# A change to a kernel

A Trainium2 kernel in Tile. Each change is traced through the code before it is run; then its result is given, and at the end why.

## The inputs

From the reference program:

~~~python
D_MODEL = 1024
BATCH = 1
SEQ = 1024
DEPTH = 1
D_MIX = D_MODEL
D_GM = D_MIX // 4
D_RG = D_MIX // 2
D_FT = D_MIX - D_GM - D_RG
GM_HEADS = 4
GM_HEAD_DIM = D_GM // GM_HEADS
GM_CHUNK = 128
RG_HEADS = 8
RG_HEAD_DIM = D_RG // RG_HEADS
RG_CONV = 4
RG_CONV_LEFT = 2
RG_C = 8.0
FT_GROUPS = 4
FT_GROUP_DIM = D_FT // FT_GROUPS
D_FF = 4 * D_MODEL
D_IN = 2 * D_GM + 2 * D_RG + D_FT
SPLITS = (D_GM, 2 * D_GM, 2 * D_GM + D_RG, 2 * D_GM + 2 * D_RG)
EPS = 1e-6
kernel_name = "hybrid_gmlp_rglru_fnet_encoder"
_drawn_inputs = setup_inputs
def setup_inputs(seed: int = 0) -> dict:
    key = jax.random.key(seed)
    ks = jax.random.split(key, 26)
    f32 = jnp.float32
    def nrm(k, shape, scale):
        return jax.random.normal(k, shape, f32) * scale
    def gain(k, shape):
        return 1.0 + 0.05 * jax.random.normal(k, shape, f32)
    u = jax.random.uniform(ks[17], (DEPTH, 2, RG_HEADS, RG_HEAD_DIM), f32, minval=0.9, maxval=0.999)
    a_base = u ** (1.0 / RG_C)
    rg_lam = jnp.log(a_base) - jnp.log1p(-a_base)
    return {
        "x": nrm(ks[0], (BATCH, SEQ, D_MODEL), 1.0),
        "c": nrm(ks[1], (BATCH, D_MODEL), 1.0),
        "w_ada": nrm(ks[2], (DEPTH, D_MODEL, 6 * D_MODEL), 0.5 * D_MODEL ** -0.5),
        "b_ada": nrm(ks[3], (DEPTH, 6 * D_MODEL), 0.01),
        "g_pre_mix": gain(ks[4], (DEPTH, D_MODEL)),
        "g_post_mix": gain(ks[5], (DEPTH, D_MODEL)),
        "w_in": nrm(ks[6], (DEPTH, D_MODEL, D_IN), D_MODEL ** -0.5),
        "gm_ln_g": gain(ks[7], (DEPTH, D_GM)),
        "gm_ln_b": nrm(ks[8], (DEPTH, D_GM), 0.01),
        "gm_w_s": nrm(ks[9], (DEPTH, GM_HEADS, GM_CHUNK, GM_CHUNK), GM_CHUNK ** -0.5),
        "gm_b_s": gain(ks[10], (DEPTH, GM_HEADS, GM_CHUNK)),
        "rg_conv_w": nrm(ks[11], (DEPTH, RG_CONV, D_RG), RG_CONV ** -0.5),
        "rg_conv_b": nrm(ks[12], (DEPTH, D_RG), 0.01),
        "rg_w_a": nrm(ks[13], (DEPTH, 2, RG_HEADS, RG_HEAD_DIM, RG_HEAD_DIM), RG_HEAD_DIM ** -0.5),
        "rg_b_a": nrm(ks[14], (DEPTH, 2, RG_HEADS, RG_HEAD_DIM), 0.01),
        "rg_w_x": nrm(ks[15], (DEPTH, 2, RG_HEADS, RG_HEAD_DIM, RG_HEAD_DIM), RG_HEAD_DIM ** -0.5),
        "rg_b_x": nrm(ks[16], (DEPTH, 2, RG_HEADS, RG_HEAD_DIM), 0.01),
        "rg_lam": rg_lam,
        "ft_w": nrm(ks[18], (DEPTH, FT_GROUPS, FT_GROUP_DIM, FT_GROUP_DIM), FT_GROUP_DIM ** -0.5),
        "ft_b": nrm(ks[19], (DEPTH, FT_GROUPS, FT_GROUP_DIM), 0.01),
        "g_mix_out": gain(ks[20], (DEPTH, D_MIX)),
        "w_out": nrm(ks[21], (DEPTH, D_MIX, D_MODEL), D_MIX ** -0.5),
        "g_pre_ff": gain(ks[22], (DEPTH, D_MODEL)),
        "g_post_ff": gain(ks[23], (DEPTH, D_MODEL)),
        "w_ff1": nrm(ks[24], (DEPTH, D_MODEL, D_FF), D_MODEL ** -0.5),
        "w_ff2": nrm(ks[25], (DEPTH, D_FF, D_MODEL), D_FF ** -0.5),
    }
def setup_inputs(seed=0):
    import zlib
    import numpy as np
    out = dict(_drawn_inputs(seed))
    spreads = {}
    factors = {'b_ada': 3.545,
     'g_pre_mix': 3.517,
     'g_post_mix': 3.531,
     'gm_ln_g': 33.548,
     'gm_ln_b': 64.0,
     'gm_b_s': 33.654,
     'rg_conv_b': 8.0,
     'rg_b_a': 64.0,
     'rg_b_x': 63.607,
     'ft_b': 39.466,
     'g_mix_out': 3.935,
     'g_pre_ff': 3.621,
     'g_post_ff': 3.984}
    for name, (base, spread) in spreads.items():
        noise = np.random.default_rng([zlib.crc32(name.encode()), seed]).standard_normal(out[name].shape)
        drawn = base * np.exp(spread * noise) if base else spread * noise
        out[name] = __import__('jax').numpy.asarray(drawn.astype(out[name].dtype))
    for name, factor in factors.items():
        out[name] = (out[name] * factor).astype(out[name].dtype)
    return out
~~~

## The kernel

This version passes the check below. Parts that the changes do not touch are left out, as marked.

~~~python
from contextlib import nullcontext
import concourse.bass as bass
import concourse.tile as tile
from concourse import mybir
from concourse._compat import with_exitstack
F32 = mybir.dt.float32
F32R = mybir.dt.float32r
AF = mybir.ActivationFunctionType
ALU = mybir.AluOpType
PSUM = bass.MemoryType.PSUM
MUL, ADD, SUB = ALU.mult, ALU.add, ALU.subtract
WARM = (1, 1, 2)
XL = 1
WP = ()
WF = True
CG = 8
FILL = False
D = 1024
S = 1024
DFF = 4096
NK = 8
EPS = 1e-6
HALF = ((0, 512), (512, 1024))
PV = {}
_n = 0
for _name, _w in (("b_ada", 48), ("g_pre_mix", 8), ("g_post_mix", 8), ("g_pre_ff", 8), ("g_post_ff", 8),
                  ("g_mix_out", 8), ("conv_w", 16), ("conv_b", 4), ("b_a", 8), ("b_x", 8), ("lam", 8),
                  ("ft_b", 2), ("ln_g", 2), ("ln_b", 2)):
    PV[_name] = (_n, _w)
    _n += _w
NPV = _n
@with_exitstack
def trunk(ctx, tc, xT, c, pv, ident, w_ada, w_k, w_in, w_v, gates, k1, k2, k3, gmft, w_out, w_ff1, w_ff2, out):
    nc = tc.nc
    const = ctx.enter_context(tc.tile_pool(name="const", bufs=1))
    pool = ctx.enter_context(tc.tile_pool(name="pool", bufs=21))
    psum = ctx.enter_context(tc.tile_pool(name="psum", bufs=8, space=PSUM))
    dram = ctx.enter_context(tc.tile_pool(name="dram", bufs=1, space=bass.MemoryType.DRAM))
    V, A, G, T = nc.vector, nc.scalar, nc.gpsimd, nc.tensor
    def tt(name, dt=F32, n=1024):
        return pool.tile([128, n], dt, tag="t", name=name)
    def th(name, dt=F32, n=512):
        return pool.tile([128, n], dt, tag="h", name=name, bufs=8)
    def pb(name="pb"):
        return psum.tile([128, 512], F32, tag="b", name=name)
    def pa(name="pa"):
        return [pb(name), pb(name)]
    def act2(out, ps, func, **kw):
        for h, (a, b) in enumerate(HALF):
            A.activation(out=out[:, a:b], in_=ps[h], func=func, **kw)
    def ctile(name, n, dt=F32, bufs=1):
        return const.tile([128, n], dt, name=name, tag=name, bufs=bufs)
    pvt = ctile("pvt", NPV)
    idt = ctile("idt", 128)
    ones = ctile("ones", 128)
    eps = ctile("eps", 1)
    mod = ctile("mod", 48)
    ab = ctile("ab", 56)
    sp = ctile("sp", 64)
    HL = const.tile([128, 8, 2, 1024], F32R, name="HL", tag="HL")
    big = const.tile([128, 8, 1024], F32, name="big", tag="big")
    x1d = dram.tile([8, 128, 1024], F32, name="x1d", tag="x1d")
    a1, b1, a2, b2, g1, g2, bp1 = (ab[:, i * 8:i * 8 + 8] for i in range(7))
    def col(name, i, n=1):
        a = PV[name][0] + i
        return pvt[:, a:a + n]
    clock = [0.0]
    tasks = []
    busy = [False]
    class Task:
        def __init__(self, gen, delay):
            self.gen, self.at, self.done = gen, clock[0] + delay, False
            tasks.append(self)
        def step(self):
            busy[0] = True
            try:
                self.at = clock[0] + (next(self.gen) or 0.0)
            except StopIteration:
                self.done = True
                tasks.remove(self)
            busy[0] = False
    def spawn(gen, delay=0.0):
        return Task(gen, delay)
    def pump():
        if busy[0]:
            return
        n = 0
        while n < 64:
            due = [t for t in tasks if t.at <= clock[0]]
            if not due:
                return
            min(due, key=lambda t: t.at).step()
            n += 1
    def join(*ts):
        for t in ts:
            while not t.done:
                t.step()
    pe = [None]
    def behind():
        return tc.issue_after(pe[0]) if pe[0] is not None else nullcontext()
    def mm(o, w, x, start, stop, more=False):
        pe[0] = T.matmul(o, w, x, start=start, stop=stop, skip_group_check=more).ins
        n = 1
        for d in o.shape[1:]:
            n *= d
        clock[0] += n / 2400.0 * (4 if w.dtype == F32 else 1)
    def mm3(outs, wh, wl, xs, start, stop, more=False):
        n = len(outs)
        for i in range(n):
            mm(outs[i], wh, xs[i][0], start, False, more)
        for i in range(n):
            mm(outs[i], wh, xs[i][1], False, False, more)
        for i in range(n):
            mm(outs[i], wl, xs[i][0], False, stop, more)
        pump()
    ld = [None]
    def load(src, n=1024, name="raw", tag="r"):
        r = pool.tile([128, n], F32, tag=tag, name=name, bufs={"r": 4}.get(tag))
        ld[0] = nc.sync.dma_start(out=r, in_=src).ins
        return r
    def split(src, n=1024, hi=None, lo=None, eng=None):
        hi = tt("hi", F32R, n) if hi is None else hi
        lo = tt("lo", F32R, n) if lo is None else lo
        A.copy(hi, src)
        (eng or V).tensor_tensor(out=lo, in0=src, in1=hi, op=SUB)
        return hi, lo
    wlist = []
    for m in (0, 1, 4, 5):
        wlist.append((("in", m), w_in[m], G))
    for i in range(2):
        wlist.append((("v", i), w_v[i], G))
    for m in (6, 7):
        wlist.append((("in", m), w_in[m], G))
    KO = (6, 7, 0, 1, 2, 3, 4, 5)
    for k in KO:
        wlist.append((("out", k), w_out[k], G))
    for f in range(4):
        wlist.append((("1", f), w_ff1[f], V))
    for b in (0, 1):
        for f in (2 * b, 2 * b + 1):
            wlist.append((("2", f), w_ff2[f], V))
    for f in (30, 31):
        wlist.append((("2", f), w_ff2[f], V))
    windex = {key: i for i, (key, _, _) in enumerate(wlist)}
    wtile, wpos = {}, [0]
    def prep_to(i):
        while wpos[0] <= min(i, len(wlist) - 1):
            key, src, eng = wlist[wpos[0]]
            wtile[key] = split(load(src, tag="r"), eng=eng)
            wpos[0] += 1
    def want(key, ahead=2):
        prep_to(windex[key] + ahead)
        return wtile[key]
    def hx(k, a, b):
        return HL[:, k, 0, a:b], HL[:, k, 1, a:b]
    def rstd(ss, n, dst, w=512, rs=None, warm=(0, 0)):
        c = w // 128
        rs = dst if rs is None else rs
        with behind():
            for i in range(warm[0]):
                mm(dst, zero[:, 0:128], cond[:, 0:512], i == 0, False)
            for i in range(c):
                mm(rs[:, i:i + 1], ss[:, i * 128:(i + 1) * 128], ones[:, 0:1], True, True)
            for i in range(warm[0], warm[0] + warm[1]):
                mm(dst, zero[:, 0:128], cond[:, 0:512], i == 0, False)
        sd = ctile("sd", 8, bufs=4)
        dg = th("dg")
        A.activation(out=sd[:, 0:c], in_=rs[:, 0:c], func=AF.Sqrt, scale=1.0 / n, bias=eps)
        with vafter():
            V.reciprocal(sd[:, 4:4 + c], sd[:, 0:c])
        dgi = V.tensor_tensor(out=dg[:, 0:w].rearrange("p (i j) -> p i j", i=c),
                              in0=idt.unsqueeze(1).to_broadcast([128, c, 128]),
                              in1=sd[:, 4:4 + c].unsqueeze(2).to_broadcast([128, c, 128]), op=MUL)
        vlast[0] = dgi.ins if vlast[0] is not None else None
        yield 2.6
        with behind():
            mm(dst[:, 0:w], ones, dg[:, 0:w], sum(warm) == 0, True)
    vlast = [None]
    def vnext(inst):
        vlast[0] = inst.ins
        return inst
    def vafter():
        return tc.issue_after(vlast[0]) if vlast[0] is not None else nullcontext()
    def run(gen):
        for _ in gen:
            pass
    crow = pool.tile([1, 1024], F32, tag="t", name="crow")
    nc.sync.dma_start(out=crow, in_=c)
    nc.sync.dma_start(out=pvt, in_=pv)
    G.memset(ones, 1.0)
    zero = th("zero")
    G.memset(zero, 0.0)
    def load_x(hh, m):
        a, b = HALF[hh]
        nc.sync.dma_start(out=big[:, m:m + 2, a:b], in_=xT[m:m + 2, :, a:b].rearrange("m p s -> p m s"))
    for m in range(0, 8, 2):
        load_x(0, m)
        if m == 0:
            nc.sync.dma_start(out=idt, in_=ident)
    cond = tt("cond")
    cps = pa("cb")
    for h, (a, b) in enumerate(HALF):
        mm(cps[h], ones[0:1, :], crow[:, a:b], True, True)
        th0 = A.activation(out=cond[:, a:b], in_=cps[h], func=AF.Tanh, scale=0.5)
        V.scalar_tensor_tensor(out=cond[:, a:b], in0=cond[:, a:b], scalar=1.0, in1=cps[h], op0=ADD, op1=MUL)
    ssl, ssa = [None], [None]
    def xsum(hh, m, ss, eng):
        a, b = HALF[hh]
        for k in (m, m + 1):
            if k == 0:
                A.activation(out=ss, in_=big[:, k, a:b], func=AF.Square)
                continue
            sq = th("sq")
            ssa[0] = A.activation(out=sq, in_=big[:, k, a:b], func=AF.Square).ins
            ssl[0] = eng.tensor_tensor(out=ss, in0=ss, in1=sq, op=ADD).ins
    wr, ar, wka, wkb = {}, {}, {}, {}
    def stage_load(k):
        if k > 0 and WF:
            wr[k] = load(w_k[k], 768, "wkr", "r")
        ar[k] = (load(w_ada[8 + k], tag="t"), load(w_ada[k], tag="t"))
        if k == 0 or not WF:
            wr[k] = load(w_k[k], 768, "wkr", "r")
    def dot_a(k, r1):
        V.scalar_tensor_tensor(out=r1, in0=r1, scalar=0.5, in1=cond, op0=MUL, op1=MUL,
                               accum_out=mod[:, 8 + k:9 + k])
        vnext(V.scalar_tensor_tensor(out=a1[:, k:k + 1], in0=mod[:, 8 + k:9 + k], scalar=bp1[:, k:k + 1],
                                     in1=col("g_pre_mix", k), op0=ADD, op1=MUL))
    def dot_b(k, r0):
        if k > 0:
            G.tensor_tensor(out=r0, in0=r0, in1=cond, op=MUL)
            A.activation(out=r0, in_=r0, func=AF.Copy, scale=0.5, accum_out=mod[:, k:k + 1])
        else:
            V.scalar_tensor_tensor(out=r0, in0=r0, scalar=0.5, in1=cond, op0=MUL, op1=MUL, accum_out=mod[:, 0:1])
        vnext(V.tensor_scalar(out=b1[:, k:k + 1], in0=mod[:, k:k + 1], scalar1=col("b_ada", k), scalar2=None, op0=ADD))
    def stage_w(k):
        WKE = G if k in WP else V
        raw = wr.pop(k)
        if k % 2 == 0:
            wka[k // 2] = tt("wka", F32R)
        wa, wb = wka[k // 2], tt("wkb", F32R)
        o = (k % 2) * 512
        split(raw[:, 0:256], 256, wa[:, o:o + 256], wa[:, o + 256:o + 512])
        split(raw[:, 256:768], 512, wb[:, 0:512], wb[:, 512:1024], WKE)
        wkb[k] = wb
    def stage_mod(k):
        r1, r0 = ar.pop(k)
        dot_a(k, r1)
        stage_w(k)
        dot_b(k, r0)
        vlast[0] = None
    hv = []
    def stage_h(k, hh, rx):
        a, b = HALF[hh]
        xk = big[:, k, a:b]
        hv.append(V.scalar_tensor_tensor(out=xk, in0=xk, scalar=a1[:, k:k + 1], in1=rx[hh], op0=MUL, op1=MUL).ins)
        A.activation(out=HL[:, k, 0, a:b], in_=xk, func=AF.Identity, bias=b1[:, k:k + 1])
        V.scalar_tensor_tensor(out=HL[:, k, 1, a:b], in0=xk, scalar=b1[:, k:k + 1], in1=HL[:, k, 0, a:b],
                               op0=ADD, op1=SUB)
    def kw(k, m):
        if m < 2:
            o = (k % 2) * 512 + m * 128
            return wka[k // 2][:, o:o + 128], wka[k // 2][:, o + 256:o + 384]
        o = (m - 2) * 128
        return wkb[k][:, o:o + 128], wkb[k][:, o + 512:o + 640]
    def stage_mm(k, hh, ps, ms):
        for m in ms:
            mm3([ps[m]], *kw(k, m), [hx(k, *HALF[hh])], k == 0 and not (m == 0 and hh == 0 and WARM[2] > 0), k == 7)
    stage_load(0)
    stage_load(1)
    rx = pa("rx")
    ss0 = th("ss")
    for m in range(0, 8, 2):
        xsum(0, m, ss0, V)
    with tc.issue_after(ssa[0]):
        A.activation(out=eps, in_=zero[:, 0:1], func=AF.Sqrt)
    G.tensor_scalar(out=eps, in0=eps, scalar1=0.0, scalar2=EPS, op0=MUL, op1=ADD)
    V.tensor_scalar(out=bp1, in0=col("b_ada", 8, 8), scalar1=1.0, scalar2=None, op0=ADD)
    r1, r0 = ar.pop(0)
    with tc.issue_after(ssl[0]):
        dot_a(0, r1)
    run(rstd(ss0, D, rx[0], rs=pb("rs"), warm=WARM[0:2]))
    ps = [pb("zk%d" % i) for i in range(6)]
    for i in range(WARM[2]):
        mm(ps[0], zero[:, 0:128], cond[:, 0:512], i == 0, False)
    with vafter():
        dot_b(0, r0)
    with vafter():
        stage_h(0, 0, rx)
    vlast[0] = None
    stage_w(0)
    stage_load(2)
    stage_mod(1)
    vlast[0] = None
    ss1 = th("ss")
    def evac_z(m, ps, hh, eng):
        a, b = HALF[hh]
        src = ps[m]
        if eng is A:
            A.copy(big[:, 2 + m, a:b], src)
        else:
            V.tensor_copy(big[:, 2 + m, a:b], src)
    for k in range(8):
        stage_mm(k, 0, ps, range(6))
        if k + 1 < 8:
            stage_h(k + 1, 0, rx)
        if k + 3 < 8:
            stage_load(k + 3)
        if XL <= k < XL + 4:
            load_x(1, 2 * (k - XL))
        if k + 2 < 8:
            stage_mod(k + 2)
        if XL < k <= XL + 4:
            xsum(1, 2 * (k - XL) - 2, ss1, V)
        if k == max(6, XL + 4):
            run(rstd(ss1, D, rx[1]))
    def consts():
        lam = col("lam", 0, 8)
        V.tensor_scalar(out=s0, in0=lam, scalar1=-1.0, scalar2=None, op0=MUL)
        V.tensor_tensor(out=s1, in0=lam, in1=s0, op=ALU.max)
        A.activation(out=s2, in_=s1, func=AF.Exp, scale=-1.0)
        with tc.issue_after(hv[CG]):
            V.tensor_scalar(out=s1, in0=s2, scalar1=2.0, scalar2=None, op0=ADD)
        V.reciprocal(s1, s1)
        V.tensor_tensor(out=s1, in0=s1, in1=s2, op=MUL)
        V.tensor_tensor(out=s2, in0=s1, in1=s1, op=MUL)
        V.tensor_scalar(out=s3, in0=s2, scalar1=2.0 / 19, scalar2=2.0 / 17, op0=MUL, op1=ADD)
        for q in (15, 13, 11, 9, 7, 5, 3, 1):
            V.tensor_tensor(out=s3, in0=s3, in1=s2, op=MUL)
            V.tensor_scalar(out=s3, in0=s3, scalar1=2.0 / q, scalar2=None, op0=ADD)
        V.tensor_tensor(out=s3, in0=s3, in1=s1, op=MUL)
        V.tensor_scalar(out=s0, in0=s0, scalar1=0.0, scalar2=None, op0=ALU.max)
        V.tensor_tensor(out=s3, in0=s3, in1=s0, op=ADD)
        V.tensor_scalar(out=m4, in0=s3, scalar1=-4.0, scalar2=None, op0=MUL)
        V.tensor_scalar(out=p2, in0=s3, scalar1=2.0, scalar2=None, op0=MUL)
        V.tensor_scalar(out=bah, in0=col("b_a", 0, 8), scalar1=0.5, scalar2=None, op0=MUL)
        V.tensor_scalar(out=bxh, in0=col("b_x", 0, 8), scalar1=0.5, scalar2=None, op0=MUL)
    s0, s1, s2, s3 = (sp[:, i * 8:i * 8 + 8] for i in range(4))
    m4, p2, bah, bxh = (sp[:, i * 8:i * 8 + 8] for i in range(4, 8))
    evac_z(0, ps, 0, A)
    stage_h(0, 1, rx)
    evac_z(1, ps, 0, V)
    evac_z(2, ps, 0, A)
    evac_z(3, ps, 0, V)
    stage_h(1, 1, rx)
    evac_z(4, ps, 0, A)
    evac_z(5, ps, 0, V)
    consts()
    ps = [pb("zk0"), pb("zk1")]
    for k in range(8):
        stage_mm(k, 1, ps, (0, 1))
        if k + 2 < 8:
            stage_h(k + 2, 1, rx)
    evac_z(0, ps, 1, A)
    evac_z(1, ps, 1, V)
    def ada(blk):
        r = load(w_ada[blk], tag="r")
        V.scalar_tensor_tensor(out=r, in0=r, scalar=0.5, in1=cond, op0=MUL, op1=MUL,
                               accum_out=mod[:, blk:blk + 1])
    def vec(dst, blk, gname, one):
        V.tensor_tensor(out=dst, in0=mod[:, blk:blk + 8], in1=col("b_ada", blk, 8), op=ADD)
        if one:
            V.tensor_scalar(out=dst, in0=dst, scalar1=1.0, scalar2=None, op0=ADD)
        if gname:
            V.tensor_tensor(out=dst, in0=dst, in1=col(gname, 0, 8), op=MUL)
    def ada_all():
        for blk in range(16, 48):
            ada(blk)
            yield 2.6
        vec(g1, 16, "g_post_mix", False)
        vec(b2, 24, None, False)
        vec(a2, 32, "g_pre_ff", True)
        vec(g2, 40, "g_post_ff", False)
    def z_mm(m, halves=(0, 1), p=None, ahead=2):
        wh, wl = want(("in", m), ahead)
        p = pa("z") if p is None else p
        for k in range(8):
            cs = slice(k * 128, k * 128 + 128)
            mm3([p[h] for h in halves], wh[:, cs], wl[:, cs],
                [hx(k, *HALF[h]) for h in halves], k == 0, k == 7)
        return p
    xr_t, xs_t = {}, {}
    def conv(t):
        z = big[:, 2 + t, :]
        xr = tt("xr")
        V.tensor_scalar(out=xr, in0=z, scalar1=col("conv_w", 8 + t), scalar2=col("conv_b", t), op0=MUL, op1=ADD)
        for k, (o0, o1, i0, i1) in ((0, (2, 1024, 0, 1022)), (1, (1, 1024, 0, 1023)), (3, (0, 1023, 1, 1024))):
            V.scalar_tensor_tensor(out=xr[:, o0:o1], in0=z[:, i0:i1], scalar=col("conv_w", k * 4 + t),
                                   in1=xr[:, o0:o1], op0=MUL, op1=ADD)
            yield 0.9
        xr_t[t] = xr
        xs_t[t] = split(xr)
    gs_t = {}
    def gate_w(t):
        gr = load(gates[t], 512, "graw")
        gs = tt("gs", F32R)
        split(gr, 512, gs[:, 0:512], gs[:, 512:1024])
        gs_t[t] = gs
    def rg(t):
        gs = gs_t.pop(t)
        xh, xl = xs_t.pop(t)
        xr = xr_t.pop(t)
        st = []
        for d in range(2):
            i = d * 4 + t
            ti, av = big[:, 2 + t, :] if d == 0 else tt("ti"), tt("av")
            pp = []
            for j in range(2):
                o = (d * 2 + j) * 128
                p = pa("gz")
                mm3(p, gs[:, o:o + 128], gs[:, 512 + o:640 + o],
                    [(xh[:, a:b], xl[:, a:b]) for a, b in HALF], True, True)
                pp.append(p)
                yield 0.1
            for h, (a, b) in enumerate(HALF):
                A.activation(out=pp[0][h], in_=pp[0][h], func=AF.Tanh, scale=0.5, bias=bah[:, i:i + 1])
            for h, (a, b) in enumerate(HALF):
                A.activation(out=ti[:, a:b], in_=pp[1][h], func=AF.Tanh, scale=0.5, bias=bxh[:, i:i + 1])
            for h, (a, b) in enumerate(HALF):
                A.activation(out=av[:, a:b], in_=pp[0][h], func=AF.Exp, scale=m4[:, i:i + 1], bias=m4[:, i:i + 1])
            for h, (a, b) in enumerate(HALF):
                last = A.activation(out=pp[0][h], in_=pp[0][h], func=AF.Tanh, scale=p2[:, i:i + 1],
                                    bias=p2[:, i:i + 1])
            V.scalar_tensor_tensor(out=ti, in0=ti, scalar=1.0, in1=xr, op0=ADD, op1=MUL)
            V.scalar_tensor_tensor(out=ti, in0=av, scalar=1.0, in1=ti, op0=ADD, op1=MUL)
            st.append((pp[0], ti, av))
            yield 2.5
        with tc.issue_after(last.ins):
            for d in range(2):
                for h in range(2):
                    A.activation(out=st[d][0][h], in_=st[d][0][h], func=AF.Sqrt, scale=0.25)
        yield 1.0
        for d in range(2):
            sq, ti, av = st[d]
            for h, (a, b) in enumerate(HALF):
                V.tensor_tensor(out=ti[:, a:b], in0=ti[:, a:b], in1=sq[h], op=MUL)
            if d == 0:
                V.tensor_tensor_scan(ti, av, ti, 0.0, op0=MUL, op1=ADD)
            else:
                V.tensor_tensor_scan(ti[:, ::-1], av[:, ::-1], ti[:, ::-1], 0.0, op0=MUL, op1=ADD)
            yield 1.2
        G.tensor_tensor(out=st[0][1], in0=st[0][1], in1=st[1][1], op=ADD)
    def norm_group(ks, n):
        for h, (a, b) in enumerate(HALF):
            s = th("gss")
            for j, k in enumerate(ks):
                if j == 0:
                    A.activation(out=s, in_=big[:, k, a:b], func=AF.Square)
                else:
                    q = th("gsq")
                    A.activation(out=q, in_=big[:, k, a:b], func=AF.Square)
                    V.tensor_tensor(out=s, in0=s, in1=q, op=ADD)
            yield 2.0
            rp = pb("grs")
            yield from rstd(s, n, rp)
            for k in ks:
                yk = big[:, k, a:b]
                V.scalar_tensor_tensor(out=yk, in0=yk, scalar=col("g_mix_out", k), in1=rp, op0=MUL, op1=MUL)
            yield 0.8
    def ysplit(k, hh):
        a, b = HALF[hh]
        split(big[:, k, a:b], 512, HL[:, k, 0, a:b], HL[:, k, 1, a:b])
    vs = []
    def v_mm(i):
        wv = [want(("v", j)) for j in range(2)]
        vs.append(tt("vs"))
        p = pa("vp")
        for n in range(4):
            o = p[n // 2][:, (n % 2) * 256:(n % 2) * 256 + 256]
            s = (i * 4 + n) * 128
            for k in range(8):
                xh, xl = hx(k, s, s + 128)
                wh, wl = (w[:, (k % 4) * 256:(k % 4) * 256 + 256] for w in wv[k // 4])
                mm(o, xh, wh, k == 0, False)
                mm(o, xh, wl, False, False)
                mm(o, xl, wh, False, k == 7)
                pump()
        act2(vs[i], p, AF.Gelu_apprx_tanh)
    kt = {}
    def ft_fold(t):
        z = big[:, 6 + t, :]
        P = tt("pq")
        G.tensor_copy(P[:, 0:513:512], z[:, 0:513:512])
        G.tensor_tensor(out=P[:, 1:512], in0=z[:, 1:512], in1=z[:, 1023:512:-1], op=ADD)
        G.tensor_tensor(out=P[:, 513:1024], in0=z[:, 1:512], in1=z[:, 1023:512:-1], op=SUB)
        q = P[:, 512:1024]
        F = tt("fo")
        G.tensor_tensor(out=F[:, 0:256], in0=P[:, 0:256], in1=P[:, 512:256:-1], op=ADD)
        G.tensor_tensor(out=F[:, 256:512], in0=P[:, 0:256], in1=P[:, 512:256:-1], op=SUB)
        G.memset(F[:, 512:513], 0.0)
        G.tensor_tensor(out=F[:, 513:768], in0=q[:, 1:256], in1=q[:, 511:256:-1], op=SUB)
        G.tensor_tensor(out=F[:, 768:1023], in0=q[:, 1:256], in1=q[:, 511:256:-1], op=ADD)
        G.tensor_copy(F[:, 1023:1024], q[:, 256:257])
        ex = th("ex", F32, 128)
        G.memset(ex, 0.0)
        G.tensor_copy(ex[:, 0:1], P[:, 256:257])
        return F, ex
    def ft_g():
        gt = th("ftg")
        p = pb("gp")
        for t in range(2):
            for i in range(2):
                o = (t * 2 + i) * 128
                mm(p[:, o:o + 128], kt[2][:, 514 + i * 128:642 + i * 128], gm[:, 768 + t * 128:896 + t * 128],
                   True, True)
        A.copy(gt, p)
        return gt
    def ft_a(t, F, ex, gt):
        p = pa("fa")
        for j in range(8):
            o = (t * 2 + j // 4) * 128
            mm(p[j // 4][:, (j % 4) * 128:(j % 4) * 128 + 128], F[:, j * 128:j * 128 + 128], gt[:, o:o + 128], True, True)
            pump()
        q = pb("fx")
        mm(q[:, 0:128], ex, gt[:, t * 256:t * 256 + 128], True, True)
        at, ax = tt("at"), th("ax", F32, 128)
        act2(at, p, AF.Copy)
        A.copy(ax, q[:, 0:128])
        return at, ax
    def ft_b(t, at, ax):
# ... lines 520 to 534 left out
        b = col("ft_b", t)
        sn = [th("sn", F32, 257), th("sn", F32, 256)]
        A.copy(sn[0], Es)
        A.copy(sn[1], Os)
        Es, Os = sn
        V.scalar_tensor_tensor(out=y[:, 0:513:2], in0=Ec, scalar=b, in1=Es, op0=ADD, op1=SUB)
        V.scalar_tensor_tensor(out=y[:, 514:1024:2], in0=Ec[:, 255:0:-1], scalar=b, in1=Es[:, 255:0:-1], op0=ADD, op1=ADD)
        V.scalar_tensor_tensor(out=y[:, 1:512:2], in0=Oc, scalar=b, in1=Os, op0=ADD, op1=SUB)
        V.scalar_tensor_tensor(out=y[:, 513:1024:2], in0=Oc[:, ::-1], scalar=b, in1=Os[:, ::-1], op0=ADD, op1=ADD)
    def rg_all():
        for t in range(4):
            if t + 1 < 4:
                gate_w(t + 1)
                nxt = conv(t + 1)
            else:
                nxt = iter(())
            for w in rg(t):
                yield w
                next(nxt, None)
            for w in nxt:
                yield w
    gate_w(0)
    run(conv(0))
    trg = spawn(rg_all(), 6.5)
    for m in range(2, 6):
        p = {m: pb("zk")}
        for k in range(8):
            stage_mm(k, 1, p, (m,))
        evac_z(m, p, 1, V if m % 2 else A)
        if m == 2:
            prep_to(0)
            kt[2] = load(k2, 770, "k2", "t")
            gm = load(gmft, 1024, "gm", "t")
        if m == 3:
            prep_to(1)
            for i, src, n in ((1, k1, 771), (3, k3, 1024)):
                kt[i] = load(src, n, "k%d" % i, "t")
    gt = ft_g()
    F = [ft_fold(t) for t in range(2)]
    for t in range(1):
        act2(big[:, t, :], z_mm(t, ahead=1), AF.Copy)
    FA = [ft_a(t, *F[t], gt) for t in range(2)]
# ... lines 577 to 588 left out
        A.activation(out=big[:, t, :], in_=big[:, t, :], func=AF.Gelu_apprx_tanh)
    for t in range(2):
        A.activation(out=graw[t], in_=graw[t], func=AF.Gelu_apprx_tanh)
        V.tensor_tensor(out=big[:, 2 + t, :], in0=big[:, 2 + t, :], in1=graw[t], op=MUL)
# ... lines 593 to 599 left out
    def vchunk(n):
        return vs[n // 4][:, (n % 4) * 256:(n % 4) * 256 + 256]
# ... lines 602 to 606 left out
        A.activation(out=rsv[:, 0:8], in_=mv3[:, :, 1], func=AF.Sqrt, bias=eps)
        yield 0.1
        V.reciprocal(rsv[:, 0:8], rsv[:, 0:8])
        V.scalar_tensor_tensor(out=rsv[:, 8:16], in0=mv3[:, :, 0], scalar=-1.0, in1=rsv[:, 0:8], op0=MUL, op1=MUL)
# ... lines 611 to 617 left out
    def smix():
        tg = th("tg", F32, 256)
        p = pb("rw")
        for h in range(4):
# ... lines 622 to 645 left out
    def gate(t, p, halves):
        a, b = HALF[halves[0]][0], HALF[halves[-1]][1]
        g = th("gg", F32, b - a)
        for h in halves:
            A.activation(out=g[:, HALF[h][0] - a:HALF[h][1] - a], in_=p[h], func=AF.Gelu_apprx_tanh)
        y = big[:, 2 + t, a:b]
        V.tensor_tensor(out=y, in0=y, in1=g, op=MUL)
# ... lines 653 to 659 left out
        V.tensor_tensor(out=big[:, t, :], in0=big[:, t, :], in1=sgt[t], op=MUL)
    tgf.append(spawn(norm_group((0, 1), 256), 2.0))
    def norm_rg(hh):
        a, b = HALF[hh]
        s = th("gss")
        for j, k in enumerate((2, 3, 4, 5)):
            if j == 0:
                A.activation(out=s, in_=big[:, k, a:b], func=AF.Square)
            else:
                q = th("gsq")
                A.activation(out=q, in_=big[:, k, a:b], func=AF.Square)
                V.tensor_tensor(out=s, in0=s, in1=q, op=ADD)
        yield 2.6
        rp = pb("grs")
        yield from rstd(s, 512, rp)
        for k in (2, 3, 4, 5):
            yk = big[:, k, a:b]
# ... lines 677 to 689 left out
    def o_evac(m, hh, p):
        a, b = HALF[hh]
        A.copy(big[:, m, a:b], p)
        if m == 0:
            osum[hh] = th("os")
            A.activation(out=osum[hh], in_=p, func=AF.Square)
        else:
            q = th("oq")
            A.activation(out=q, in_=p, func=AF.Square)
            V.tensor_tensor(out=osum[hh], in0=osum[hh], in1=q, op=ADD)
    def proj(hh, outer, late):
        a, b = HALF[hh]
        n = 4 if outer else 0
        ps = [pb("op%d" % i) for i in range(n)]
        for j, k in enumerate(KO if outer else ()):
            if j == 4:
                join(*late)
# ... lines 707 to 719 left out
    def load_half(src, m, hh):
        a, b = HALF[hh]
        xh = pool.tile([128, 512], F32, tag="y", name="xh", bufs=4)
        nc.sync.dma_start(out=xh, in_=src[m][:, a:b])
        return xh
    def resid(hh):
        a, b = HALF[hh]
        r1 = pb("r1")
        yield from rstd(osum[hh], D, r1)
        s = th("xs")
        for m in range(8):
            o = big[:, m, a:b]
# ... lines 732 to 734 left out
            if m == 0:
                A.activation(out=s, in_=o, func=AF.Square)
            else:
                q = th("xq")
                A.activation(out=q, in_=o, func=AF.Square)
                V.tensor_tensor(out=s, in0=s, in1=q, op=ADD)
            yield 2.1
        yield 2.0
        r2 = pb("r2")
        yield from rstd(s, D, r2)
        for m in range(8):
            o = big[:, m, a:b]
            u = th("u2")
            V.scalar_tensor_tensor(out=u, in0=o, scalar=a2[:, m:m + 1], in1=r2, op0=MUL, op1=MUL)
            A.activation(out=HL[:, m, 0, a:b], in_=u, func=AF.Identity, bias=b2[:, m:m + 1])
# ... lines 750 to 758 left out
    def ff1(f, halves, ahead=2):
# ... lines 760 to 762 left out
        if len(halves) == 2:
# ... lines 764 to 766 left out
            ft[f] = (hi, lo)
        else:
            hl = tt("fhl", F32R)
            hi, lo = ft[f, halves[0]] = hl[:, 0:512], hl[:, 512:1024]
# ... lines 771 to 775 left out
        for h in halves:
            A.activation(out=r[:, HALF[h][0] - a:HALF[h][1] - a], in_=p[h], func=AF.Relu)
        A.activation(out=hi, in_=r, func=AF.Square)
        V.tensor_tensor(out=r, in0=r, in1=r, op=MUL)
        V.tensor_tensor(out=lo, in0=r, in1=hi, op=SUB)
    def ff2(b, halves, first, ahead=2):
        fs = (2 * b, 2 * b + 1)
        ws = [want(("2", f), ahead) for f in fs]
        for m in range(8):
# ... lines 785 to 789 left out
            for h in halves:
                acc = big[:, m, HALF[h][0]:HALF[h][1]]
                if first:
                    V.tensor_copy(acc, p[h])
                else:
                    V.tensor_tensor(out=acc, in0=acc, in1=p[h], op=ADD)
    order = [None]
    def hlsplit(raw, eng, name):
        t = tt(name, F32R)
        with tc.issue_after(order[0]) if order[0] is not None else nullcontext():
            order[0] = A.copy(t[:, 0:512], raw).ins
        eng.tensor_tensor(out=t[:, 512:1024], in0=raw, in1=t[:, 0:512], op=SUB)
        return t[:, 0:512], t[:, 512:1024]
    def comb(x, y, op, eng, name):
        t = th(name)
        eng.tensor_tensor(out=t, in0=x, in1=y, op=op)
        return t
    hT = {}
    def h_comb(p):
        def raw(k, h):
            t = th("hr")
            a, b = HALF[h]
            G.tensor_tensor(out=t, in0=HL[:, k, 0, a:b], in1=HL[:, k, 1, a:b], op=ADD)
            return t
# ... lines 814 to 825 left out
        V.tensor_tensor(out=dst[1], in0=T4, in1=dst[0], op=SUB)
# ... lines 827 to 832 left out
    class FF1:
        def __init__(self, b):
            self.b, self.S, self.W = b, {}, {}
        def load(self):
            b = self.b
            wa, wb = (load(w_ff1[f]) for f in (2 * b, 2 * b + 1))
            self.a = wa[:, 0:512], wa[:, 512:1024], wb[:, 0:512], wb[:, 512:1024]
        def prep(self, i):
            a11, a12, a21, a22 = self.a
            S, q = self.S, O1[i]
            if q == "M6":
                S[1] = comb(a21, a22, ADD, G, "S1")
                S[2] = comb(S[1], a11, SUB, G, "S2")
            raw = {"M1": lambda: a11, "M2": lambda: a12, "M4": lambda: a22, "M5": lambda: S[1],
                   "M6": lambda: S[2], "M7": lambda: comb(a11, a21, SUB, G, "S3"),
                   "M3": lambda: comb(a12, S[2], SUB, V, "S4")}[q]()
            self.W[q] = hlsplit(raw, G, "wc")
        def step(self, i):
            q = O1[i]
            if i == 0:
                self.y = [pool.tile([128, 512], F32, tag="y", name="y", bufs=4) for _ in range(4)]
# ... lines 854 to 861 left out
            for k in range(4):
                cs = slice(k * 128, k * 128 + 128)
                mm3([p], wh[:, cs], wl[:, cs], [hT[q, k]], first and k == 0, k == 3, not first)
            if q == "M1":
                A.copy(c21, p)
            elif q == "M2":
                A.activation(out=c11, in_=p, func=AF.Relu)
                A.activation(out=c11, in_=c11, func=AF.Square)
            elif q == "M6":
                V.tensor_tensor(out=c21, in0=c21, in1=p, op=ADD)
# ... lines 872 to 876 left out
            elif q == "M4":
                V.tensor_tensor(out=c21, in0=c21, in1=p, op=SUB)
                self.act(c21)
            else:
                V.tensor_tensor(out=c12, in0=c12, in1=p, op=ADD)
                self.act(c12)
                self.act(c22)
                ya_t[self.b] = self.y
        def act(self, c):
            A.activation(out=c, in_=c, func=AF.Relu)
            A.activation(out=c, in_=c, func=AF.Square)
    class FF2:
        def __init__(self, b):
            self.b, self.S, self.W, self.X = b, {}, {}, {}
        def load(self):
            b = self.b
            ra, rb = (load(w_ff2[f]) for f in (2 * b, 2 * b + 1))
            self.a = ra[:, 0:512], rb[:, 0:512], ra[:, 512:1024], rb[:, 512:1024]
        def prep(self, i):
            a11, a12, a21, a22 = self.a
            S, q = self.S, O2[i]
            if q == "M5":
                S[1] = comb(a21, a22, ADD, G, "S1")
            if q == "M3":
                S[2] = comb(S[1], a11, SUB, G, "S2")
            raw = {"M1": lambda: a11, "M2": lambda: a12, "M4": lambda: a22, "M5": lambda: S[1],
                   "M6": lambda: S[2], "M7": lambda: comb(a11, a21, SUB, G, "S3"),
                   "M3": lambda: comb(S[2], a12, SUB, V, "S4")}[q]()
            self.W[q] = hlsplit(raw, G, "wc")
        def xprep(self, i):
            b11, b12, b21, b22 = ya_t[self.b]
            S, q = self.S, O2[i]
            if q == "M4":
                S["T1"] = comb(b12, b11, SUB, V, "T1")
                S["T2"] = comb(b22, S["T1"], SUB, V, "T2")
            raw = {"M1": lambda: b11, "M2": lambda: b21, "M3": lambda: b22, "M5": lambda: S["T1"],
                   "M6": lambda: S["T2"], "M4": lambda: comb(S["T2"], b21, SUB, V, "T4"),
                   "M7": lambda: comb(b22, b12, SUB, V, "T3")}[q]()
            self.X[q] = hlsplit(raw, V, "xc")
        def step(self, i):
            q = O2[i]
            first = q not in ("M1", "M5", "M3")
            if first:
                self.p = [pb("f2") for _ in range(4)]
# ... lines 921 to 923 left out
            for m in range(4):
                cs = slice(m * 128, m * 128 + 128)
                mm3([ps[m]], wh[:, cs], wl[:, cs], [x], first, True, not first)
            for m in range(4):
                acc, op = {"M2": (big[:, 4 + m, 0:512], SUB), "M1": (big[:, m, 0:512], ADD),
# ... lines 929 to 933 left out
    def last(b, lo, hi, final):
# ... lines 935 to 939 left out
        for j in range(8 // g):
# ... lines 941 to 947 left out
            V.tensor_tensor(out=acc, in0=acc, in1=p[:, 0:g * n].rearrange("p (m s) -> p m s", m=g), op=ADD)
            q = th("fq", F32, g * n)
            A.activation(out=q.rearrange("p (m s) -> p m s", m=g), in_=acc, func=AF.Square)
            if final or j < 2:
                sums.append(q)
            else:
                V.tensor_tensor(out=sums[j % 2], in0=sums[j % 2], in1=q, op=ADD)
            for m in range(j * g, j * g + g):
                A.activation(out=big[:, m, lo:hi], in_=big[:, m, lo:hi], func=AF.Copy, scale=g2[:, m:m + 1])
        return sums
    def finish(sums, lo, hi, wait, engs, hold=()):
# ... lines 959 to 969 left out
        if n == 128:
            parts = [t[:, e * n:e * n + n] for t in sums for e in range(g)]
            with behind():
                for j, t in enumerate(parts):
                    mm(r[:, 0:n], ones, t, j == 0, j == len(parts) - 1)
            rr = th("rr", F32, n)
            A.activation(out=rr, in_=r[:, 0:n], func=AF.Sqrt, scale=1.0 / D, bias=eps)
            V.reciprocal(rr, rr)
        else:
            with behind():
                for i in range(c):
# ... lines 981 to 983 left out
            sd = ctile("sd", 8, bufs=4)
            dg = th("dgt", F32, n)
            A.activation(out=sd[:, 0:c], in_=r[:, 0:c], func=AF.Sqrt, scale=1.0 / D, bias=eps)
            V.reciprocal(sd[:, 4:4 + c], sd[:, 0:c])
# ... lines 988 to 995 left out
        for j in range(8 // g):
# ... lines 997 to 999 left out
            engs[j].tensor_tensor(out=o, in0=o, in1=xin[m // mt][:, m % mt:m % mt + g, :], op=ADD)
            if g > 1 or j % 2 == 1:
                m = m if g > 1 else m - 1
                e = m + max(g, 2)
                nc.sync.dma_start(out=out[m:e, :, lo:hi].rearrange("m p s -> p m s"), in_=big[:, m:e, lo:hi])
            yield 0.9
# ... lines 1006 to 1011 left out
    def h_all():
        for p in range(4):
            h_comb(p)
            yield 4.0
    B0 = 2
    b1s = {b: FF1(b) for b in range(B0, 16)}
    b2s = {b: FF2(b) for b in range(B0, 15)}
    b1s[B0].load()
    for f in range(4):
        ff1(f, (1,))
# ... lines 1022 to 1026 left out
        V.tensor_tensor(out=big[:, m, 512:1024], in0=big[:, 4 + m, 512:1024], in1=big[:, m, 512:1024], op=SUB)
        V.tensor_tensor(out=big[:, 4 + m, 512:1024], in0=big[:, 4 + m, 512:1024], in1=big[:, 4 + m, 0:512], op=SUB)
        V.tensor_tensor(out=big[:, 4 + m, 0:512], in0=big[:, 4 + m, 0:512], in1=big[:, m, 0:512], op=SUB)
    OFF, LEAD, XLEAD, LOAD = 3.0, 4.0, 3.0, 8.0
    ev = []
    for b in range(B0, 16):
        t0 = 14.0 * (b - B0)
        if b > B0:
            ev.append((t0 - LOAD, b1s[b].load, ()))
        for i in range(7):
            ev.append((t0 + 2 * i - LEAD, b1s[b].prep, (i,)))
            ev.append((t0 + 2 * i, b1s[b].step, (i,)))
        if b < 15:
            t0 += 14.0 + OFF
            ev.append((t0 - LOAD, b2s[b].load, ()))
            for i in range(7):
                ev.append((t0 + 2 * i - LEAD, b2s[b].prep, (i,)))
# ... lines 1044 to 1053 left out
        V.tensor_tensor(out=big[:, 4 + m, 0:512], in0=big[:, 4 + m, 0:512], in1=big[:, m, 0:512], op=ADD)
# ... lines 1055 to 1064 left out
    for t in tf:
        while not t.done and t.at < 1e8:
            t.step()
    join(*tf)
def _layout(inp):
# ... lines 1070 to 1112 left out
    return {
# ... lines 1114 to 1116 left out
        "ident": np.eye(128, dtype=f32),
        "w_ada": f("w_ada")[0].T.reshape(48, 128, 1024),
        "w_k": w_in[:, 1024:].reshape(8, 128, 768),
        "w_in": wi,
        "w_v": wv,
# ... lines 1122 to 1128 left out
def kernel(**inputs):
# ... lines 1130 to 1134 left out
    for name, a in _layout(inputs).items():
        a = np.ascontiguousarray(a)
        arrays[f"in_{name}_dram"] = a
        args.append(nc.dram_tensor(f"in_{name}_dram", a.shape, mybir.dt.from_np(a.dtype), kind="ExternalInput").ap())
    args.append(nc.dram_tensor("out_0_dram", (8, 128, 1024), F32, kind="ExternalOutput").ap())
# ... lines 1140 to 1145 left out
~~~

## The check

Each version is built for the chip and then run in the instruction-level simulator with its race detector on. The run must end, and the outputs must be finite and agree with the reference within bounds. A version can fail by a data race, a semaphore race, a deadlock, NaN or inf, wrong values, a read of memory that it has not written, or a refusal by the build. The simulator fills memory that was never written with NaN and refuses most reads of bytes that still belong to an earlier tile. Tile gives a tile its slot at its first write; tiles of one tag take their slots in the order in which the code first writes them, while other ready work may be reordered; a deadlock over slots is found when the kernel is built.

## Change 1, to the kernel above

~~~diff
--- before.py
+++ after.py
@@ -10,7 +10,10 @@
 PSUM = bass.MemoryType.PSUM
 MUL, ADD, SUB = ALU.mult, ALU.add, ALU.subtract
 WARM = (1, 1, 2)
-XL = 1
+XL = 5
+AF1 = 2
+DB = ()
+MO = 0
 WP = ()
 WF = True
 CG = 8
@@ -199,7 +202,12 @@
             nc.sync.dma_start(out=idt, in_=ident)
     cond = tt("cond")
     cps = pa("cb")
+    sq0 = {}
     for h, (a, b) in enumerate(HALF):
+        if h == 1:
+            for k in (0, 1):
+                sq0[k] = th("sq")
+                A.activation(out=sq0[k], in_=big[:, k, 0:512], func=AF.Square)
         mm(cps[h], ones[0:1, :], crow[:, a:b], True, True)
         th0 = A.activation(out=cond[:, a:b], in_=cps[h], func=AF.Tanh, scale=0.5)
         V.scalar_tensor_tensor(out=cond[:, a:b], in0=cond[:, a:b], scalar=1.0, in1=cps[h], op0=ADD, op1=MUL)
@@ -215,18 +223,18 @@
             ssl[0] = eng.tensor_tensor(out=ss, in0=ss, in1=sq, op=ADD).ins
     wr, ar, wka, wkb = {}, {}, {}, {}
     def stage_load(k):
-        if k > 0 and WF:
-            wr[k] = load(w_k[k], 768, "wkr", "r")
-        ar[k] = (load(w_ada[8 + k], tag="t"), load(w_ada[k], tag="t"))
-        if k == 0 or not WF:
-            wr[k] = load(w_k[k], 768, "wkr", "r")
+        if k < AF1:
+            ar[k] = (load(w_ada[8 + k], tag="t"), load(w_ada[k], tag="t"))
+        else:
+            ar[k] = (load(w_ada[k], tag="t"), load(w_ada[8 + k], tag="t"))[::-1]
+        wr[k] = load(w_k[k], 768, "wkr", "r")
     def dot_a(k, r1):
         V.scalar_tensor_tensor(out=r1, in0=r1, scalar=0.5, in1=cond, op0=MUL, op1=MUL,
                                accum_out=mod[:, 8 + k:9 + k])
         vnext(V.scalar_tensor_tensor(out=a1[:, k:k + 1], in0=mod[:, 8 + k:9 + k], scalar=bp1[:, k:k + 1],
                                      in1=col("g_pre_mix", k), op0=ADD, op1=MUL))
     def dot_b(k, r0):
-        if k > 0:
+        if k not in DB:
             G.tensor_tensor(out=r0, in0=r0, in1=cond, op=MUL)
             A.activation(out=r0, in_=r0, func=AF.Copy, scale=0.5, accum_out=mod[:, k:k + 1])
         else:
@@ -268,9 +276,16 @@
     stage_load(0)
     stage_load(1)
     rx = pa("rx")
-    ss0 = th("ss")
-    for m in range(0, 8, 2):
-        xsum(0, m, ss0, V)
+    ss0 = (sq0[0], None)
+    for k in range(2, 8):
+        sq0[k] = th("sq")
+        if k == 7:
+            V.tensor_tensor(out=sq0[7], in0=big[:, 7, 0:512], in1=big[:, 7, 0:512], op=MUL)
+        else:
+            ssa[0] = A.activation(out=sq0[k], in_=big[:, k, 0:512], func=AF.Square).ins
+        for x, y in {2: ((0, 1),), 3: ((2, 3),), 4: ((0, 4),), 5: ((2, 5), (0, 2)), 7: ((7, 6), (0, 7))}.get(k, ()):
+            ssl[0] = V.tensor_tensor(out=sq0[x], in0=sq0[x], in1=sq0[y], op=ADD).ins
+    ss0 = sq0[0]
     with tc.issue_after(ssa[0]):
         A.activation(out=eps, in_=zero[:, 0:1], func=AF.Sqrt)
     G.tensor_scalar(out=eps, in0=eps, scalar1=0.0, scalar2=EPS, op0=MUL, op1=ADD)
@@ -311,8 +326,16 @@
             stage_mod(k + 2)
         if XL < k <= XL + 4:
             xsum(1, 2 * (k - XL) - 2, ss1, V)
-        if k == max(6, XL + 4):
+        if k == XL + 4:
             run(rstd(ss1, D, rx[1]))
+    z0 = []
+    if XL > 3:
+        for k in range(8, XL + 5):
+            if XL <= k < XL + 4:
+                load_x(1, 2 * (k - XL))
+            if XL < k <= XL + 4:
+                xsum(1, 2 * (k - XL) - 2, ss1, V)
+        run(rstd(ss1, D, rx[1]))
     def consts():
         lam = col("lam", 0, 8)
         V.tensor_scalar(out=s0, in0=lam, scalar1=-1.0, scalar2=None, op0=MUL)
~~~

### Trace

1. The hunks, in order.
- Constants: `XL` 1 to 5; new `AF1 = 2`, `DB = ()`, `MO = 0` (no printed use).
- `cond` loop: at h == 1, two `th("sq")` tiles (tag "h", `bufs=8`) get squares of `big[:, 0:2, 0:512]` on ScalarE.
- `stage_load`: order of DMAs into tags "t" and "r".
- `dot_b`: condition becomes `k not in DB`; touches r0, `mod[:, k]`, GpSimd and ScalarE.
- `ss0`: six more "sq" tiles of tag "h", summed as a tree on VectorE.
- k loop: condition for `rstd(ss1, ...)` becomes `k == XL + 4`.
- New block: rest of `load_x(1, ·)`, `xsum`, and `rstd(ss1, D, rx[1])` after the loop; touches `big[:, :, 512:1024]`, `ss1`, PSUM tag "b".

2. Are the early squares fed? `load_x(0, m)` for m = 0, 2, 4, 6 precedes `cond = tt("cond")`, and m = 0 writes `big[:, 0:2, 0:512]`. Both squares read written data. ScalarE reading and writing SBUF in fp32 is legal. Neighbours on ScalarE are the Tanh of h = 0 and of h = 1; neither reads a tag "h" tile.

3. The sum tree by hand.
- k=2: sq0 += sq1. sq1 has no later reader.
- k=3: sq2 += sq3. sq3 finished.
- k=4: sq0 += sq4, now chunks 0,1,4. sq4 finished.
- k=5: sq2 += sq5 gives 2,3,5; sq0 += sq2 gives 0 to 5. sq5 and sq2 finished.
- k=6: written only.
- k=7: VectorE squares chunk 7; sq7 += sq6; sq0 += sq7 gives 0 to 7.
Each chunk counts once, matching the divisor D = 1024. Every input is written earlier under its own name. Both SBUF inputs of each `tensor_tensor` start at partition 0.

4. Does tag "h" run out of its 8 slots? First writes in code order: `zero`, sq0, sq1, ..., sq7: nine tiles. `zero` is held through the warm matmuls into `ps[0]`, sq0 until the `rs` matmuls. sq7 is the ninth and needs a release. sq1 is released by the add at k=2, which needs only sq0 and sq1 and comes before the sq7 write on VectorE. So sq7 gets that slot. Next is `dg` in `rstd`, by which time sq2 to sq7 are finished. Then `ss1`, now first written at k=6. A later tile cannot take a slot ahead of an earlier one, since first writes follow code order. No cycle forms; the peak stays at 8.

5. Issue edges. `ssa[0]` is the Square of chunk 6, and the Sqrt on `eps` follows it on ScalarE. `ssl[0]` is the add (0, 7), and `dot_a(0, r1)` follows it on VectorE. Both edges point from an earlier-traced instruction to a later one. The adds need neither `eps` nor `a1`.

6. `stage_load` pairing. For k ≥ 2 the tuple is `(w_ada[k], w_ada[8 + k])[::-1]`, so `r1, r0 = ar.pop(k)` yields r1 = `w_ada[8+k]`, r0 = `w_ada[k]`. `dot_a` accumulates r1 into `mod[:, 8 + k]`, `dot_b` r0 into `mod[:, k]`. The rows match. Tag "r" has 4 slots: `wr[0..2]` before the loop, `wr[3]` at k=0, `wr[4]` at k=1 after `stage_w(0)`, `stage_w(1)` and `stage_w(2)` have been traced. The tiles are the same as before; the "r" load now comes last in code.

7. `dot_b(0, r0)`. `0 not in ()` is true, so GpSimd computes r0·cond, all SBUF, which GpSimd may access. ScalarE Copy with `scale=0.5` and `accum_out=mod[:, 0:1]` sums 0.5·r0·cond along the free dimension, the same quantity as the VectorE form. It runs under `with vafter():`; `vlast[0]` was set by `vnext` in `dot_a` and then to `dgi.ins` in `rstd`. The edge applies only to instructions on that engine, so only the `b1` write is queued behind `dgi`. That write reads `mod[:, 0:1]`, a tracked read-after-write on the ScalarE output. `stage_h(0, 0, rx)` reads `b1[:, 0:1]` after it.

8. The moved second half, XL = 5.
- Loads: k=5 m=0, k=6 m=2, k=7 m=4; in the new block `range(8, 10)`, k=8 m=6, k=9 none.
- Sums: k=6 m=0, k=7 m=2, k=8 m=4, k=9 m=6.
Each `xsum` follows the load of its pair by one trip. At m=0 the `k == 0` branch writes `ss1` before any add. `k == 9` never holds inside the loop, and `XL > 3` runs `rstd(ss1, D, rx[1])` once, before `stage_h(0, 1, rx)` first reads `rx[1]`.

9. Does the later half-1 load collide with other uses of `big`? `stage_h(k, 0)` and `evac_z(m, ps, 0, ·)` touch columns 0:512 only. Columns 512:1024 are first overwritten by `stage_h(0, 1)` and `evac_z(·, 1)`, both traced after the last `xsum`. The read-before-overwrite order is a tracked dependency.

10. PSUM tag "b", 8 banks. First writes: `cps` ×2, `rx[0]` (warm matmul), `rs`, six `zk`, then `rx[1]`. `cps` finish with `cond`, `rs` with the Sqrt. Live at the last `rstd`: `rx[0]`, six `zk`, `rx[1]`: 8 at most, and `rx[0]` has its last reader in `stage_h(7, 0)` at k=6. `rx[1]` needs no evacuation of a `zk` bank to get its slot.

11. Written bits of `rx[1]`. `warm=(0, 0)`, `rs = dst`: four single-column matmuls with start, read by the Sqrt, then `mm(dst[:, 0:w], ones, dg, sum(warm) == 0, True)` with start true. The Trainium skill, "PSUM — Partial Sum Buffer", states that such a matmul clears the bits of its own bank only and overwrites. The `zk` groups sit in other banks and have stopped at k=7. `behind()` now points at the last matmul of `stage_mm(7, 0)`, which does not depend on `rx[1]`.

12. `hv[CG]`: entries 0 to 7 come from half 0, entry 8 from `stage_h(0, 1)`, traced before `consts()`. The index exists. The `clock` only loses no matmul and gains none, and tasks are spawned later, relative to it.

13. Tag "t", 21 slots. Long-lived: `cond`, 4 `wka`, 8 `wkb` = 13. Loads run at most three stages ahead in code, 6 tiles, with `crow` finished: 19. Each r0 and r1 is released by `dot_a` or `dot_b`, which take no "t" slot. The DMA swap changes which of a pair comes first, not the count. The left-out parts follow all changed lines and are not relied on. `z0` and `(sq0[0], None)` are never used.

14. Weighing. No step reached a failure. The riskiest new access is the write of `sq0[7]`, the ninth tag "h" tile against 8 slots; it is closed by the add (0, 1) at k=2, which frees sq1 ahead of it. Next is the new order of additions in `ss0`, which shifts only fp32 rounding. The forecast is a pass, with a slot deadlock at build as the remaining risk.

Verdict before the run: it passes the check (chance of passing: 85 in 100).

### Result

The version passed the check.

## Why change 1 passed

A near version deadlocked:

~~~text
DeadlockException: Deadlock detected!
Tile sq_126 (needed by I-127, InstTensorTensor from kernel.py::284) is waiting for a slot of tag 'h' of pool 'pool' (bufs=8); all of that tag's slots are held by sq_116, sq_118, sq_120, sq_122, sq_124, sq_93, sq_95, zero_80.
Tile graw_956 (needed by I-957, InstDMACopy from kernel.py::122) is waiting for a slot of tag 'r' of pool 'pool' (bufs=4); all of that tag's slots are held by graw_657, graw_793, raw_637, raw_742.
Tile xh_2464 (needed by I-2465, InstDMACopy from kernel.py::751) is waiting for a slot of tag 'y' of pool 'pool' (bufs=4); all of that tag's slots are held by xh_2383, xh_2395, xh_2419, xh_2439.
[cut]
~~~

From that version to this one:

~~~diff
--- before.py
+++ after.py
@@ -277,6 +277,5 @@
     stage_load(1)
     rx = pa("rx")
-    ss0 = th("ss")
-    sqs = th("sqs")
+    ss0 = (sq0[0], None)
     for k in range(2, 8):
         sq0[k] = th("sq")
@@ -285,11 +284,7 @@
         else:
             ssa[0] = A.activation(out=sq0[k], in_=big[:, k, 0:512], func=AF.Square).ins
-    V.tensor_tensor(out=ss0, in0=sq0[0], in1=sq0[1], op=ADD)
-    V.tensor_tensor(out=sqs, in0=sq0[2], in1=sq0[3], op=ADD)
-    V.tensor_tensor(out=ss0, in0=ss0, in1=sq0[4], op=ADD)
-    V.tensor_tensor(out=sqs, in0=sqs, in1=sq0[5], op=ADD)
-    V.tensor_tensor(out=ss0, in0=ss0, in1=sq0[6], op=ADD)
-    V.tensor_tensor(out=sqs, in0=sqs, in1=sq0[7], op=ADD)
-    ssl[0] = V.tensor_tensor(out=ss0, in0=ss0, in1=sqs, op=ADD).ins
+        for x, y in {2: ((0, 1),), 3: ((2, 3),), 4: ((0, 4),), 5: ((2, 5), (0, 2)), 7: ((7, 6), (0, 7))}.get(k, ()):
+            ssl[0] = V.tensor_tensor(out=sq0[x], in0=sq0[x], in1=sq0[y], op=ADD).ins
+    ss0 = sq0[0]
     with tc.issue_after(ssa[0]):
         A.activation(out=eps, in_=zero[:, 0:1], func=AF.Sqrt)
~~~

The tightest place is tag "h", allocated with `bufs=8`. The change gives it nine early tiles: `zero` and `sq0[0]` to `sq0[7]`. By the check's rule, a tile takes its slot at its first write, in code order within a tag, and a slot returns only after the tile's last access. The ninth, `sq0[7]`, therefore needs a release first. The in-place add `V.tensor_tensor(out=sq0[x], in0=sq0[x], in1=sq0[y], op=ADD)` with pair `(0, 1)` at k=2 supplies it: it allocates nothing, needs only `sq0[0]` and `sq0[1]`, and is the last reader of `sq0[1]`.

The near version shows what that prevents. Its message has `sq_126`, needed by an InstTensorTensor, waiting for tag 'h' while seven `sq` tiles and `zero_80` hold all 8 slots; that is the k == 7 VectorE square, the one `tensor_tensor` that writes an `sq` tile first. There every add stood after the loop, and the first two wrote new tag "h" tiles, `ss0` and `sqs`, whose first writes come after that of `sq0[7]`. No `sq` tile could be released before `sq0[7]` had a slot. `zero` could not be released either: its readers include the warm matmuls that follow the `rs` matmuls on `ss0`. The waits on tags 'r' and 'y' are likely downstream of this stall.

The passing kernel's `xsum` added each `sq` into `ss` at once. The pass is a simulator result; the chip is not run.

The trace in hindsight. The forecast was right. Step 4 decided it: nine tag "h" tiles against 8 slots, with `sq0[1]` freed by the add (0, 1) before the `sq0[7]` write; step 14 named that write as the riskiest. Step 13's count of 19 against 21 slots of tag "t" rested on "at most three stages ahead in code", a code-order estimate and not a schedule; the build settles that no slot deadlock forms there. The result also closes the remaining risk named in step 14 and the rounding of the reordered sum, within the check's bounds. No step relied on left-out lines.

To carry over. When a change keeps more tiles of one tag alive at once, as a tree sum does, list the first writes in code order against `bufs`, counting long-lived tiles such as `zero`. For the first tile over the limit, find a last reader that needs neither that tile nor a new slot of that tag behind it.
